# A change to a kernel

A Trainium2 kernel in Tile for eight cores. Each change is traced through the code before it is run; then its result is given, and at the end why.

## The inputs

From the reference program:

~~~python
D_MODEL = 1024
BATCH = 1
SEQ = 256
DEPTH = 2
CHUNK = 64
N_A_LAYERS = DEPTH // 2
N_B_LAYERS = DEPTH - N_A_LAYERS
A_HEADS = 8
A_HEAD_DIM = D_MODEL // A_HEADS
B_HEADS = 16
B_HEAD_DIM = D_MODEL // B_HEADS
LEFT_CHUNKS = 8
BAND = (LEFT_CHUNKS + 1) * CHUNK
REL_MIN = -(CHUNK - 1)
REL_MAX = 256
N_REL = REL_MAX - REL_MIN + 1
ATTN_SCALE = B_HEAD_DIM ** -0.5
N_GROUPS = 4
EXPERTS_PER_GROUP = 8
N_EXPERTS = N_GROUPS * EXPERTS_PER_GROUP
TOP_K = 2
D_EXPERT = 512
MOE_BLOCK = 256
D_PLE = 256
EPS = 1e-6
NEG_INF = -1e30
kernel_name = "yoco_hgrn2_chunkattn_hiermoe"
_drawn_inputs = setup_float32
def setup_float32(seed: int = 0) -> dict:
    key = jax.random.key(0)
    ks = jax.random.split(key, 24)
    f32 = jnp.float32
    D, F, E, G = D_MODEL, D_EXPERT, N_EXPERTS, N_GROUPS
    def nrm(k, shape, scale):
        return jax.random.normal(k, shape, f32) * scale
    def gain(k, shape):
        return 1.0 + 0.05 * jax.random.normal(k, shape, f32)
    return {
        "x": nrm(ks[0], (BATCH, SEQ, D), 1.0),
        "p": nrm(ks[1], (DEPTH, BATCH, SEQ, D_PLE), 1.0),
        "a_w_in": nrm(ks[2], (N_A_LAYERS, D, 4 * D), D ** -0.5),
        "a_lb_logits": nrm(ks[3], (N_A_LAYERS + 1, D), 0.1),
        "a_out_norm": gain(ks[4], (N_A_LAYERS, D)),
        "a_w_o": nrm(ks[5], (N_A_LAYERS, D, D), D ** -0.5),
        "kv_norm": gain(ks[6], (D,)),
        "w_kv": nrm(ks[7], (D, 2 * D), D ** -0.5),
        "b_w_q": nrm(ks[8], (N_B_LAYERS, D, D), D ** -0.5),
        "b_rel_bias": nrm(ks[9], (N_B_LAYERS, B_HEADS, N_REL), 0.5),
        "b_w_o": nrm(ks[10], (N_B_LAYERS, D, D), D ** -0.5),
        "norm_mix": gain(ks[11], (DEPTH, D)),
        "norm_ffn": gain(ks[12], (DEPTH, D)),
        "norm_ple": gain(ks[13], (DEPTH, D)),
        "moe_w_group": nrm(ks[14], (DEPTH, D, G), D ** -0.5),
        "moe_b_group": nrm(ks[15], (DEPTH, G), 0.01),
        "moe_w_expert": nrm(ks[16], (DEPTH, D, E), D ** -0.5),
        "moe_b_expert": nrm(ks[17], (DEPTH, E), 0.01),
        "moe_w_gate": nrm(ks[18], (DEPTH, E, D, F), D ** -0.5),
        "moe_w_up": nrm(ks[19], (DEPTH, E, D, F), D ** -0.5),
        "moe_w_down": nrm(ks[20], (DEPTH, E, F, D), F ** -0.5),
        "ple_w_proj": nrm(ks[21], (DEPTH, D_PLE, D), D_PLE ** -0.5),
        "ple_w_gate": nrm(ks[22], (DEPTH, D, D), D ** -0.5),
        "final_norm": gain(ks[23], (D,)),
    }
def setup_float32(seed=0):
    import zlib
    import numpy as np
    out = dict(_drawn_inputs(seed))
    spreads = {}
    factors = {'kv_norm': 3.638, 'norm_ple': 3.227, 'moe_b_group': 8.0, 'moe_b_expert': 5.076}
    for name, (base, spread) in spreads.items():
        noise = np.random.default_rng([zlib.crc32(name.encode()), seed]).standard_normal(out[name].shape)
        drawn = base * np.exp(spread * noise) if base else spread * noise
        out[name] = __import__('jax').numpy.asarray(drawn.astype(out[name].dtype))
    for name, factor in factors.items():
        out[name] = (out[name] * factor).astype(out[name].dtype)
    return out
def setup_inputs():
    return {k: jnp.asarray(v).astype(jnp.bfloat16) for k, v in setup_float32(0).items()}
~~~

## The kernel

This version passes the check below. Parts that the changes do not touch are left out, as marked.

~~~python
from contextlib import ExitStack
import concourse.bass as bass
from concourse import mybir
AX8 = ("core_a", "core_b", "hbm")
BF = mybir.dt.bfloat16
HF = mybir.dt.float16
FR = mybir.dt.float32r
F32 = mybir.dt.float32
ALU = mybir.AluOpType
AF = mybir.ActivationFunctionType
X = mybir.AxisListType.X
GROUPS = [list(range(8))]
EPS = 1e-6
D = 1024
WBUFS = 28
WARM = (9, 11, 9, 11, 4, 9, 12, 3, 13)
SHARE = {
    "snd": "xs", "rcv": "xn0", "fix": "xs", "snd10": "winf", "snd11": "winq", "rcv10": "winv", "rcv11": "wino", "oQall": "hT0", "wp1": "junk",
    "wq1": "winf", "wk1": "winq", "wv1": "winv", "wg0": "wino", "wob": "woa",
    "p0": "sig", "p0T": "lnf", "pp0": "k0", "pp1": "gc", "x2Q": "eg", "jQa": "l2", "jQb": "l2",
    "eQ": "lnf", "ep0": "so", "x3Q": "rso", "x2T": "xT", "x3T": "xTa", "xTb": "xT", "bias": "S", "sc": "eb", "wn": "hid",
    "x2b": "ki", "x2QT": "sq0", "xmy": "oT0", "tp0": "v0", "oT1": "ki", "kT": "qd", "qT": "t1", "vv": "at", "oQ": "kt",
    "oall": "xb",
}
FLIGHT = 3300.0
def input_shard_spec():
    return {
        "a_lb_logits": (None, AX8),
        "a_out_norm": (None, AX8),
        "a_w_o": (None, None, AX8),
        "b_w_q": (None, None, AX8),
        "b_w_o": (None, None, AX8),
        "b_rel_bias": (None, AX8, None),
        "moe_w_gate": (None, AX8, None, None),
        "moe_w_up": (None, AX8, None, None),
        "moe_w_down": (None, AX8, None, None),
    }
class K:
    def __init__(self, tc, ins, outs, es):
        self.tc, self.nc, self.ins, self.out = tc, tc.nc, ins, outs[0]
# ... lines 41 to 43 left out
        self.ps = es.enter_context(tc.psum_pool(name="ps", bufs=5))
# ... lines 45 to 52 left out
    def uid(self, s):
        self.n += 1
        return f"{s}_{self.n}"
    def c(self, shape, dt, name):
        return self.cp.tile(shape, dt, name=name, tag=SHARE.get(name, name))
    def p1(self, shape, dt=F32):
        return self.ps.tile(shape, dt, name=self.uid("p1"), tag="p1")
    def p2(self, shape, dt=F32):
        return self.ps2.tile(shape, dt, name=self.uid("p2"), tag="p2")
    def w(self, shape, dt, tag):
        return self.wk.tile(shape, dt, name=self.uid(tag), tag=SHARE.get(tag, tag))
    def load(self, out, in_):
        tc = self.tc
        d = self.nc.sync.dma_start(out=out, in_=in_)
        if self.bulk:
            tc.add_manual_dep(d.ins, self.bulk[-1].ins.name, mybir.DependencyInfo(mybir.DependencyClass.NoSync, mybir.DependencyReason.DATA), reason="order")
        n = 1
        for q in out.shape:
            n *= q
        run = out.shape[-1] * 2
        cost = max(n * 2 / 330.0 * (2 if run < 512 else 1), 60.0)
        fly = cost
        for k in range(len(self.bulk) - 1, -1, -1):
            fly += self.cost[k]
            if (fly > FLIGHT and len(self.bulk) - k >= 4) or len(self.bulk) - k >= 8:
                tc.add_manual_dep(d.ins, self.bulk[k].ins.name, mybir.DependencyInfo(mybir.DependencyClass.Sync, mybir.DependencyReason.DATA), reason="flight")
                break
        self.cost.append(cost)
        self.bulk.append(d)
        return d
    def warm(self, after, n):
        if n and self.wps is None:
            self.wps = self.psw.tile([128, 512], F32, name="wps", tag="wps")
        for k in range(n):
            m = self.nc.tensor.matmul(self.wps[:], self.identh[:], self.ktz[:].rearrange("p c t -> p (c t)"), start=True, stop=True)
            if k == 0:
                self.order(after, m)
        return m if n else after
    def mm(self, out, lhsT, rhs, start, stop, **kw):
        return self.nc.tensor.matmul(out, lhsT, rhs, start=start, stop=stop, **kw)
    def tr(self, out, in_):
        n = in_.shape[0]
        idn = self.ident if in_.dtype == BF else self.identh
        return self.nc.tensor.transpose(out, in_, idn[0:n, 0:n])
    def act(self, out, in_, func, **kw):
        a = self.nc.scalar.activation(out, in_, func, **kw)
        if self.tab is not None:
            self.order(self.tab, a)
        return a
    def order(self, a, b):
        self.tc.add_manual_dep(b.ins, a.ins.name, mybir.DependencyInfo(mybir.DependencyClass.NoSync, mybir.DependencyReason.DATA), reason="order")
    def table(self, name, after=None):
        t = self.nc.scalar.preload_act_table_set(name)
        if after is not None:
            self.order(after, t)
        self.tab = t
    def sigm(self, out, in_, scale):
        u = self.w([128, in_.shape[-1]], F32, "sgu%d" % in_.shape[-1])
        self.act(u[:], in_, AF.Exp, scale=scale)
        self.act(u[:], u[:], AF.Ln, bias=1.0)
        self.act(out, u[:], AF.Exp, scale=-1.0)
    def rsqrt(self, out, in_, n):
        t = self.w(list(in_.shape), F32, "rsq%d" % in_.shape[-1])
        self.act(t[:], in_, AF.Ln, scale=1.0 / n, bias=self.epst[0 : in_.shape[0], :])
        self.rs_last = self.act(out, t[:], AF.Exp, scale=-0.5)
    def gather_all(self, dst, src, pat):
        with self.tc.collective(replica_groups=GROUPS, shared_outs=[dst], sems=1) as cc:
            (r,) = cc.sems
            inc = cc.remote_dma_broadcast_einops(dst, src, remote_sem=r, repeat=pat)
            cc.wait_inc(r, inc, acquire=[dst])
    def all_to_all(self, dst, src, pat):
        with self.tc.collective(replica_groups=GROUPS, shared_outs=[dst], sems=1) as cc:
            (r,) = cc.sems
            inc = cc.remote_dma_broadcast_einops(dst, src, remote_sem=r, rearrange=pat)
            cc.wait_inc(r, inc, acquire=[dst])
    def setup(self):
        nc, ins = self.nc, self.ins
# ... lines 130 to 132 left out
        pid = self.pid_sp
        x = self.xs = self.c([128, 2, D], BF, "xs")
        for i in range(2):
            self.load(x[:, i, :], ins["x"][0, 128 * i : 128 * (i + 1), :])
        self.table("natural_log_exp_and_others")
        self.woa = self.c([128, 8, 128], BF, "woa")
        woa = ins["a_w_o"][0].rearrange("(r p) c -> p r c", p=128)
        for h in range(2):
            self.load(self.woa[:, 4 * h : 4 * h + 4, :], woa[:, 4 * h : 4 * h + 4, :])
        rows = self.c([64, 128], BF, "rows")
        nc.vector.memset(rows[:], 0.0)
        def row8(ap, r0, n):
            self.order(self.tab, nc.scalar.dma_start(out=rows[r0 : r0 + n, :], in_=ap))
        row8(ins["norm_mix"][:, :].rearrange("l (r p) -> (l r) p", p=128), 0, 16)
        row8(ins["a_lb_logits"][:, :], 57, 2)
# ... lines 148 to 151 left out
        self.win = []
        for j, nm in ((1, "f"), (0, "q"), (2, "v"), (3, "o")):
            t = self.c([128, 8, 128], BF, "win" + nm)
            self.load(t[:], ins["a_w_in"][0, :, bass.ds(pid * 128 + j * D, 128)].rearrange("(r p) c -> p r c", p=128))
            self.win.append(t)
        self.xcol = self.c([128, 2, 128], BF, "xcol")
        self.wr, self.rb = [], []
        self.router_loads(0)
        c = self.c
        ones = self.ones = c([128, 128], BF, "ones")
        nc.vector.memset(ones[:], 1.0)
        self.epst = c([128, 1], F32, "epst")
        nc.vector.memset(self.epst[:], EPS)
        ident = self.ident = c([128, 128], BF, "ident")
        g.affine_select(out=ident[:], in_=ones[:], pattern=[[-1, 128]], compare_op=ALU.is_equal, fill=0.0, base=0, channel_multiplier=1)
        identh = self.identh = c([128, 128], HF, "identh")
        nc.vector.tensor_copy(identh[:], ident[:])
        onesh = self.onesh = c([128, 128], HF, "onesh")
        nc.vector.memset(onesh[:], 1.0)
        jrev = self.jrev = c([128, 128], BF, "jrev")
        g.affine_select(out=jrev[:], in_=ones[:], pattern=[[1, 128]], compare_op=ALU.is_equal, fill=0.0, base=-127, channel_multiplier=1)
        ust = self.ust = c([128, 128], BF, "ust")
        g.affine_select(out=ust[:], in_=ones[:], pattern=[[1, 128]], compare_op=ALU.is_gt, fill=0.0, base=0, channel_multiplier=-1)
        mbd = self.mbd = c([128, 128], BF, "mbd")
        g.affine_select(out=mbd[:], in_=ones[:], pattern=[[1, 128]], compare_op=ALU.is_ge, fill=0.0, base=0, channel_multiplier=-1)
        nc.vector.memset(mbd[0:64, 64:128], 0.0)
        a01 = self.a01 = c([128, 4, 64], F32, "a01")
        nc.vector.memset(a01[:], 1.0)
        nc.vector.memset(a01[:, :, 0:1], 0.0)
        io = self.iota = c([128, 32], F32, "iota")
        g.iota(io[:], pattern=[[1, 32]], base=-1000, channel_multiplier=0, allow_small_or_imprecise_dtypes=True)
        ktz = self.ktz = c([128, 4, 128], HF, "ktz")
        nc.gpsimd.memset(ktz[:], 0.0)
# ... lines 185 to 188 left out
        E = self.E = c([128, 2, 32], HF, "E")
        nc.vector.memset(E[:], 0.0)
        e16 = c([128, 16], F32, "e16")
        nc.vector.tensor_reduce(e16[:], ident[:].rearrange("p (R a) -> p a R", a=16), axis=X, op=ALU.add)
        nc.vector.tensor_copy(E[:, 0, 0:16], e16[:])
        nc.vector.tensor_copy(E[:, 1, 16:32], e16[:])
        j4 = self.j4 = c([128, 4, 32], F32, "j4")
        j32 = c([128, 32], F32, "j32")
        nc.vector.tensor_reduce(j32[:], ident[:].rearrange("p (j t) -> p t j", j=4), axis=X, op=ALU.add)
        nc.vector.tensor_copy(j4[:], j32[:].unsqueeze(1).to_broadcast([128, 4, 32]))
        pr = self.p1([128, 64], BF)
        self.tr(pr[:], rows[:])
        vec = self.vec = c([128, 64], F32, "vec")
        nc.vector.tensor_copy(vec[:], pr[:])
        self.gmix = [vec[:, 0:8], vec[:, 8:16]]
        self.gffn = [vec[:, 16:24], vec[:, 24:32]]
        self.gple = [vec[:, 32:40], vec[:, 40:48]]
        self.gkv = vec[:, 48:56]
        self.gown = c([128, 2], F32, "gown")
        for l in range(2):
            nc.vector.tensor_copy(self.gown[:, l : l + 1], vec[:, 16 + 8 * l : 24 + 8 * l][:, bass.ds(self.pid_v, 1)])
        self.gq = c([128, 8], F32, "gq")
        nc.vector.tensor_scalar(self.gq[:], vec[:, 8:16], 0.125, None, op0=ALU.mult)
        self.onorm = vec[:, 56:57]
        lb = self.lb = c([128, 4], F32, "lb")
        t = c([128, 2], F32, "lbt")
        nc.vector.tensor_sub(t[:, 0:1], vec[:, 58:59], vec[:, 57:58])
        self.act(t[:, 1:2], t[:, 0:1], AF.Exp)
        self.act(t[:, 1:2], t[:, 1:2], AF.Ln, bias=1.0)
        self.act(lb[:, 0:1], t[:, 1:2], AF.Exp, scale=-1.0)
        nc.vector.tensor_sub(lb[:, 1:2], t[:, 0:1], t[:, 1:2])
        rb = ins["b_rel_bias"][0]
        for h in range(2):
            def win(start, np_, nt):
                a = rb[h, start : start + 1]
                return bass.AP(a.tensor, a.offset, [[1, np_], [1, nt]])
            h0, h1 = self.H[h]
            g.dma_start(out=h0[64:128, :], in_=win(0, 64, 128))
            g.dma_start(out=h0[0:64, 64:128], in_=win(0, 64, 64))
            g.dma_start(out=h1[:], in_=win(64, 128, 128))
    def fold(self, w, g, n, after):
        f = self.nc.gpsimd.tensor_tensor(w.bitcast(HF), w, g.unsqueeze(2).to_broadcast([128, 8, n]), op=ALU.mult)
        self.tc.add_manual_dep(f.ins, after.ins.name, mybir.DependencyInfo(mybir.DependencyClass.Sync, mybir.DependencyReason.DATA), reason="behind the exchange")
    def moe_loads(self, l):
        ins = self.ins
        g, u, d = [], [], []
        for dst, nm in ((g, "moe_w_gate"), (u, "moe_w_up")):
            for k in range(8):
                t = self.wp.tile([128, 4, 512], BF, name=f"{nm}{l}_{k}", tag="w")
# ... lines 238 to 240 left out
        for hf in range(2):
            for f in range(4):
                t = self.wp.tile([128, 4, 512], BF, name=f"wd{l}_{hf}_{f}", tag="w")
# ... lines 244 to 247 left out
    def router_loads(self, l):
        ins = self.ins
        t = self.c([128, 8, 36], BF, f"wr{l}")
        self.load(t[:, :, 0:4], ins["moe_w_group"][l].rearrange("(r p) c -> p r c", p=128))
        self.load(t[:, :, 4:36], ins["moe_w_expert"][l].rearrange("(r p) c -> p r c", p=128))
        self.wr.append(t)
        b = self.c([128, 36], BF, f"rb{l}")
        self.load(b[:, 0:4], ins["moe_b_group"][l, :].partition_broadcast(128))
        self.load(b[:, 4:36], ins["moe_b_expert"][l, :].partition_broadcast(128))
        self.rb.append(b)
    def mid_loads(self):
        nc, ins, pid = self.nc, self.ins, self.pid_sp
        def pk(t, ap):
            ap = ap.rearrange("(r p) c -> p r c", p=128)
            for h in range(2):
                self.load(t[:, 4 * h : 4 * h + 4, :], ap[:, 4 * h : 4 * h + 4, :])
        self.wg0 = self.c([128, 8, 128], BF, "wg0")
        pk(self.wg0, ins["ple_w_gate"][0, :, bass.ds(pid * 128, 128)])
        self.p0 = self.c([128, 2, 256], BF, "p0")
        self.load(self.p0[:], ins["p"][0, 0].rearrange("(i p) k -> p i k", p=128))
        self.wp0 = self.c([128, 2, 128], BF, "wp0")
        self.load(self.wp0[:], ins["ple_w_proj"][0, :, bass.ds(pid * 128, 128)].rearrange("(r p) c -> p r c", p=128))
        self.wqkv = [self.c([128, 8, 128], BF, nm) for nm in ("wq1", "wk1", "wv1")]
        pk(self.wqkv[0], ins["b_w_q"][0])
        pk(self.wqkv[1], ins["w_kv"][:, bass.ds(pid * 128, 128)])
        pk(self.wqkv[2], ins["w_kv"][:, bass.ds(pid * 128 + D, 128)])
        self.wob = self.c([128, 8, 128], BF, "wob")
        pk(self.wob, ins["b_w_o"][0])
        self.router_loads(1)
        self.pm = self.c([32, 256], BF, "pm")
        self.load(self.pm[:], ins["p"][1, 0, bass.ds(pid * 32, 32), :])
        self.wp1 = self.c([128, 2, D], BF, "wp1")
        for k in range(2):
            self.load(self.wp1[:, k, :], ins["ple_w_proj"][1, 128 * k : 128 * (k + 1), :])
    def mid_pre0(self, after):
        nc = self.nc
        self.fold(self.wg0[:], self.gple[0], 128, after)
        pt = self.p1([128, 2, 256], BF)
        for i in range(2):
            for k in range(2):
                self.tr(pt[:, k, 128 * i : 128 * (i + 1)], self.p0[:, i, 128 * k : 128 * (k + 1)])
        p0T = self.c([128, 2, 256], BF, "p0T")
        nc.vector.tensor_copy(p0T[:], pt[:])
        pp = self.p1([128, 256])
        for k in range(2):
            self.mm(pp[:], self.wp0[:, k, :], p0T[:, k, :], k == 0, k == 1)
        self.pp0 = self.c([128, 256], F32, "pp0")
        self.act(self.pp0[:], pp[:], AF.Copy)
        self.fold(self.wqkv[0][:], self.gq, 128, after)
    def mid_pre1(self, after):
        nc = self.nc
        self.fold(self.wqkv[1][:], self.gkv, 128, after)
        self.fold(self.wqkv[2][:], self.gkv, 128, after)
        self.bias = self.c([128, 2, 3, 128], BF, "bias")
        for h in range(2):
            pb = self.p1([128, 3, 128])
            for blk, j in ((0, 0), (1, 1), (2, 0)):
                self.mm(pb[:, blk, :], self.H[h][j][:], self.jrev[:], True, True)
            if h:
                self.act(self.bias[:, h], pb[:], AF.Copy)
            else:
                nc.vector.tensor_copy(self.bias[:, h], pb[:])
        pmt = self.p1([128, 2, 32], BF)
        for k in range(2):
            self.tr(pmt[:, k, :], self.pm[:, 128 * k : 128 * (k + 1)])
        self.pmT = self.c([128, 2, 32], BF, "pmT")
        nc.vector.tensor_copy(self.pmT[:], pmt[:])
    def tail_loads(self):
        ins, nc = self.ins, self.nc
        self.wg1 = []
        for qr in range(4):
            t = self.wp.tile([128, 2, D], BF, name=f"wg1_{qr}", tag="w")
            for q in range(2):
                r = 2 * qr + q
                self.load(t[:, q, :], ins["ple_w_gate"][1, 128 * r : 128 * (r + 1), :])
            self.wg1.append(t)
        self.fnQ = self.c([128, 256], BF, "fnQ")
        for j in range(4):
            self.load(self.fnQ[32 * j : 32 * (j + 1), :], ins["final_norm"][256 * j : 256 * (j + 1)].partition_broadcast(32))
    def tail_pre(self, after):
        pp = self.p1([128, 256])
        for k in range(2):
            for j in range(4):
                m = self.mm(pp[32 * j : 32 * (j + 1), :], self.pmT[:, k, :], self.wp1[:, k, 256 * j : 256 * (j + 1)], k == 0, k == 1)
                self.order(after, m)
        self.pp1 = self.c([128, 256], F32, "pp1")
        self.nc.vector.tensor_copy(self.pp1[:], pp[:])
    def hgrn(self):
        nc, c = self.nc, self.c
        xs = self.xs
        ss = c([128, 2], F32, "ss0")
        junk = c([128, 2, D], BF, "junk")
        self.act(junk[:, 0, :], xs[:, 0, :], AF.Square, accum_out=ss[:, 0:1])
        nc.vector.scalar_tensor_tensor(junk[:, 1, :], xs[:, 1, :], 1.0, xs[:, 1, :], op0=ALU.mult, op1=ALU.mult, accum_out=ss[:, 1:2])
        rs = c([128, 2], F32, "rs0")
        self.rsqrt(rs[:], ss[:], D)
        xn = c([128, 2, D], HF, "xn0")
        hT = c([128, 8, 256], HF, "hT0")
        for i in range(2):
            nc.vector.tensor_scalar(xn[:, i, :], xs[:, i, :], rs[:, i : i + 1], None, op0=ALU.mult)
            pt = self.p1([128, 8, 128], HF)
            for r in range(8):
                self.tr(pt[:, r, :], xn[:, i, 128 * r : 128 * (r + 1)])
            hi = hT[:, :, 128 * i : 128 * (i + 1)]
            nc.vector.tensor_tensor(hi[:, 0:5, :], pt[:, 0:5, :], self.gmix[0][:, 0:5].unsqueeze(2).to_broadcast([128, 5, 128]), op=ALU.mult)
            for r in range(5, 8):
                self.act(hi[:, r, :], pt[:, r, :], AF.Copy, scale=self.gmix[0][:, r : r + 1])
        wf, wq, wv, wo = self.win
        def projT(w):
            p = self.p1([128, 256])
            for r in range(8):
                self.mm(p[:], w[:, r, :], hT[:, r, :], r == 0, r == 7)
            return p
        pf = projT(wf)
        pq = projT(wq)
# ... lines 363 to 368 left out
        z = c([128, 256], F32, "sig")
        nc.vector.tensor_scalar(z[:], pf[:], -80.0, None, op0=ALU.max)
        u = c([128, 256], F32, "k0")
        self.act(u[:], z[:], AF.Exp, scale=-1.0)
# ... lines 373 to 398 left out
        at = c([128, 2, 128], HF, "at")
        for i in range(2):
            sl = slice(128 * i, 128 * (i + 1))
            self.mm(pa[:, i, :], ki[:, sl], qd[:, sl], True, True)
        nc.vector.tensor_tensor(at[:], pa[:], self.mbd[:].unsqueeze(1).to_broadcast([128, 2, 128]), op=ALU.mult)
        pP = self.p1([128, 3, 128])
        for ch in range(3):
            self.mm(pP[:, ch, :], self.ktz[:, ch, :], v[:, ch // 2, :], True, True)
        S = c([128, 3, 128], F32, "S")
        Sb = c([128, 3, 128], FR, "Sb")
        nc.vector.tensor_copy(S[:, 0, :], pP[:, 0, :])
        for ch in (1, 2):
            nc.vector.scalar_tensor_tensor(S[:, ch, :], S[:, ch - 1, :], eg[:, ch, 63:64], pP[:, ch, :], op0=ALU.mult, op1=ALU.add)
        self.act(Sb[:], S[:], AF.Copy)
        pO = self.p1([128, 256])
        for i in range(2):
            self.mm(pO[:, 128 * i : 128 * (i + 1)], v[:, i, :], at[:, i, :], True, False)
            for h in range(2):
                ch = 2 * i + h
                if ch:
                    self.mm(pO[:, 64 * ch : 64 * ch + 64], Sb[:, ch - 1, :], qd[:, 64 * ch : 64 * ch + 64], False, h == 1)
        so = c([128, 256], F32, "so")
        self.sigm(so[:], po[:], -1.0)
        nc.vector.tensor_tensor(so[:], po[:], so[:], op=ALU.mult)
        sq = c([128, 256], HF, "sq0")
        self.act(sq[:], pO[:], AF.Square)
        pss = self.p1([128, 256])
        self.mm(pss[:], self.ones[:], sq[:], True, True)
        rso = c([128, 256], F32, "rso")
        self.rsqrt(rso[:], pss[:], 128)
        t1 = c([128, 256], F32, "t1")
        nc.vector.scalar_tensor_tensor(t1[:], pO[:], self.onorm, so[:], op0=ALU.mult, op1=ALU.mult)
        oT = c([128, 256], HF, "oT0")
        nc.vector.tensor_tensor(oT[:], t1[:], rso[:], op=ALU.mult)
        nc.vector.tensor_copy(self.xcol[:], self.xs[:, :, bass.ds(self.pid_v * 128, 128)])
        px = self.p1([128, 256], BF)
        for i in range(2):
            self.tr(px[:, 128 * i : 128 * (i + 1)], self.xcol[:, i, :])
        self.xT = c([128, 256], F32, "xT")
        nc.vector.tensor_copy(self.xT[:], px[:])
        return oT
    def share_x(self, xT, name, gain=None, warm=0):
        nc, c = self.nc, self.c
        pay = c([128, 258], HF, "pay" + name)
        if gain is None:
            self.act(pay[:, 0:256], xT[:], AF.Copy)
        else:
            self.act(pay[:, 0:256], xT[:], AF.Copy, scale=gain)
        sq = self.w([128, 256], HF, "sqs")
        nc.vector.tensor_tensor(sq[:], xT[:], xT[:], op=ALU.mult)
        pp = self.p1([128, 2])
        for i in range(2):
            m = self.mm(pp[:, i : i + 1], sq[:, 128 * i : 128 * (i + 1)], self.onesh[:, 0:1], True, True)
        self.paid = nc.vector.tensor_copy(pay[:, 256:258].bitcast(BF), pp[:])
        xall = self.wk.tile([128, 8, 258], HF, name="xall" + name, tag="xall" + "ab"[self.n_x % 2])
        self.n_x += 1
        self.gather_all(xall[:], pay[:], "R p f -> S p R f")
        self.warmed = self.warm(m, warm)
        ss = c([128, 2], F32, "ssx" + name)
        nc.vector.tensor_reduce(ss[:], xall[:, :, 256:258].bitcast(BF).rearrange("p r i -> p i r"), axis=X, op=ALU.add)
        rs = c([128, 2], F32, "rsx" + name)
        self.rsqrt(rs[:], ss[:], D)
        return xall, rs
    def spread(self, rs, warm=0):
        v = self.nc.vector
        dg = self.w([128, 2, 128], HF, "dg")
        for i in range(2):
            v.tensor_scalar(dg[:, i, :], self.identh[:], rs[:, i : i + 1], None, op0=ALU.mult)
        p = self.p1([128, 256])
        m = self.mm(p[:], self.onesh[:], dg[:].rearrange("p i t -> p (i t)"), True, True)
        self.warm(m, warm)
        rb = self.w([128, 256], F32, "rsb")
        self.act(rb[:], p[:], AF.Copy)
        return rb
    def out_proj(self, oT, wo, xT, name, after=None, warm=0):
        nc, c = self.nc, self.c
        oall = self.wk.tile([128, 8, 256], HF, name="oall" + name, tag="xb")
        self.gather_all(oall[:], oT[:], "R p f -> S p R f")
        self.warm(after, warm)
        p = self.p1([128, 256])
        for r in range(8):
            self.mm(p[:], wo[:, r, :], oall[:, r, :], r == 0, r == 7)
        xn = c([128, 256], F32, "xT" + name)
        nc.vector.tensor_tensor(xn[:], p[:], xT[:], op=ALU.add)
        return xn
    def moe(self, l, xall, rs, wts, warm=0):
        nc, c, w = self.nc, self.c, self.w
# ... lines 486 to 490 left out
        xb = self.wk.tile([128, 2, D], HF, name=f"xb{l}", tag="xb")
# ... lines 492 to 516 left out
        pp = self.p1([128, 3, 4])
# ... lines 518 to 529 left out
        most = w([128, 1], mybir.dt.int32, "most")
# ... lines 531 to 542 left out
        E = mybir.EngineType
# ... lines 544 to 556 left out
        last = self.act(ld[:], ld[:], AF.Exp)
        M = w([128, 2, 32], F32, "M")
# ... lines 559 to 572 left out
        last = self.act(eb[:], pG[:], AF.Silu)
# ... lines 574 to 594 left out
        Y = w([128, 2, 512], HF, "Y")
# ... lines 596 to 603 left out
    def overflow(self):
        l, flag, xall, rs, pos, gmy = self.spill
        nc, ins = self.nc, self.ins
        v = nc.vector
        buf = [self.cp.tile([128, 4, 512], BF, name=f"ova{l}", tag="hT0"), self.wk.tile([128, 4, 512], BF, name=f"ovb{l}", tag="xb")]
# ... lines 609 to 612 left out
        hT = self.wk.tile([128, 4, 128], HF, name=f"ovh{l}", tag="rsq256")
        yf = self.wk.tile([128, 2, 512], HF, name=f"ovy{l}", tag="eb")
# ... lines 615 to 618 left out
        with self.tc.If(flag > 0, preferred_fallthrough_block=False):
            v.tensor_copy(perm[:, :, 0:64].rearrange("p i (s a) -> p i s a", s=4), self.identh[:].rearrange("p (s i a) -> p i s a", s=4, i=2))
            v.scalar_tensor_tensor(gov[:], pos[:], -968.0, gmy[:], op0=ALU.is_ge, op1=ALU.mult)
            with self.tc.For_i(0, 4, hint_engines=()) as e:
                for i in range(2):
# ... lines 624 to 647 left out
                    if l == 0:
                        for b in range(8):
                            self.tr(pT[:, b, :], yv[:, 128 * b : 128 * (b + 1)])
                        v.tensor_tensor(self.fix[:, :, sl], self.fix[:, :, sl], pT[:], op=ALU.add)
                    else:
                        lo = slice(64 * i, 64 * i + 64)
                        for j in range(2):
                            for hf in range(2):
                                fx = self.fix[lo, j, 512 * hf : 512 * (hf + 1)]
                                self.mm(pG[lo, :], perm[:, j, 0:64], yf[:, hf, :], True, True)
                                v.tensor_tensor(fx, fx, pG[lo, :], op=ALU.add)
    def combine0(self, halves, xT, warm=0):
        nc, c = self.nc, self.c
        snd = c([128, 8, 256], HF, "snd")
        for hf, (Y, selT) in enumerate(halves):
            for u in range(2):
                p = self.p1([128, 2, 256])
                q = 4 * hf + 2 * u
                for j in range(2):
                    b = 256 * u + 128 * j
                    self.mm(p[:, j, :], self.identh[:], self.fix[:, q + j, :], True, False)
                    m = self.mm(p[:, j, :], Y[:, b : b + 128], selT[:].rearrange("p i t -> p (i t)"), False, True)
                if u:
                    last = self.act(snd[:, q : q + 2, :], p[:], AF.Copy)
                else:
                    last = nc.vector.tensor_copy(snd[:, q : q + 2, :], p[:])
        rcv = c([128, 8, 256], HF, "rcv")
        self.all_to_all(rcv[:], snd[:], "R p S f -> S p R f")
        self.mid_pre0(self.warm(m, warm))
        p = self.p1([128, 256])
        for r in range(8):
            self.mm(p[:], self.identh[:], rcv[:, r, :], r == 0, r == 7)
        x2 = c([128, 256], F32, "x2T")
        nc.vector.tensor_tensor(x2[:], p[:], xT[:], op=ALU.add)
        return x2
    def ple0(self, x2, warm=(0, 0)):
        nc, c = self.nc, self.c
        xall, rs = self.share_x(x2, "p0", warm=warm[0])
        self.mid_pre1(self.warmed)
        pz = self.p1([128, 256])
        for r in range(8):
            self.mm(pz[:], self.wg0[:, r, :].bitcast(HF), xall[:, r, 0:256], r == 0, r == 7)
        self.table("sigmoid_and_others", self.rs_last)
        rb = self.spread(rs, warm[1])
        e = c([128, 256], F32, "ep0")
        nc.vector.tensor_tensor(e[:], pz[:], rb[:], op=ALU.mult)
        last = self.act(e[:], e[:], AF.Sigmoid)
        self.table("natural_log_exp_and_others", last)
        nc.vector.tensor_tensor(e[:], e[:], self.pp0[:], op=ALU.mult)
        x3 = c([128, 256], F32, "x3T")
        nc.vector.tensor_tensor(x3[:], e[:], x2[:], op=ALU.add)
        return x3
    def attn(self, xall, rs, warm=0):
        nc, c = self.nc, self.c
        v = nc.vector
        wq, wk, wv = self.wqkv
        rb = None
        qk = []
        for w, nm in ((wk, "kT"), (wq, "qT")):
            p = self.p1([128, 256])
            for r in range(8):
                self.mm(p[:], w[:, r, :].bitcast(HF), xall[:, r, 0:256], r == 0, r == 7)
            if rb is None:
                rb = self.spread(rs)
            t = c([128, 256], HF, nm)
            v.tensor_tensor(t[:], p[:], rb[:], op=ALU.mult)
            qk.append(t)
        kT, qT = qk
        ps = self.p2([128, 2, 512])
        for i in range(2):
            for h in range(2):
                sl = slice(64 * h, 64 * h + 64)
                self.mm(ps[:, h, 128 * i : 128 * i + 128 * (i + 1)], qT[sl, 128 * i : 128 * (i + 1)], kT[sl, 0 : 128 * (i + 1)], True, True)
        pv = self.p1([128, 2, 128])
        vv = c([128, 2, 128], HF, "vv")
        for i in range(2):
            for r in range(8):
                m = self.mm(pv[:, i, :], xall[:, r, 128 * i : 128 * (i + 1)], wv[:, r, :].bitcast(HF), r == 0, r == 7)
        self.warm(m, warm)
        for i in range(2):
            self.act(vv[:, i, :], pv[:, i, :], AF.Copy, scale=rs[:, i : i + 1])
        bias = self.bias[:].rearrange("p h b t -> p h (b t)")
        sc = self.w([128, 2, 384], F32, "sc")
        mx = self.w([128, 2, 2], F32, "mx")
        sm = self.w([128, 2, 2], F32, "sm")
        wn = self.w([128, 2, 384], HF, "wn")
        wT = c([128, 2, 3, 128], HF, "wT")
        po = self.p1([128, 256])
        oT = c([128, 256], HF, "oT1")
        for i in range(2):
            cs = slice(128 * i, 128 * i + 128 * (i + 1))
            for h in range(2):
                v.tensor_tensor_reduce(sc[:, h, cs], ps[:, h, cs], bias[:, h, cs], scale=-1.0, scalar=3e38, op0=ALU.add, op1=ALU.min, accum_out=mx[:, i, h : h + 1])
                self.act(sc[:, h, cs], sc[:, h, cs], AF.Exp, scale=-1.0, bias=mx[:, i, h : h + 1], accum_out=sm[:, i, h : h + 1])
            v.reciprocal(sm[:, i, :], sm[:, i, :])
            pw = self.p1([128, 2, i + 1, 128], HF)
            for h in range(2):
                v.tensor_scalar(wn[:, h, cs], sc[:, h, cs], sm[:, i, h : h + 1], None, op0=ALU.mult)
                for sb in range(i + 1):
                    self.tr(pw[:, h, sb, :], wn[:, h, 128 * (i + sb) : 128 * (i + sb + 1)])
            v.tensor_copy(wT[:, :, i : 2 * i + 1, :], pw[:])
            for h in range(2):
                for sb in range(i + 1):
                    self.av = self.mm(po[64 * h : 64 * h + 64, 128 * i : 128 * (i + 1)], vv[:, sb, 64 * h : 64 * h + 64], wT[:, h, i + sb, :], sb == 0, sb == i)
            self.act(oT[:, 128 * i : 128 * (i + 1)], po[:, 128 * i : 128 * (i + 1)], AF.Copy)
        return oT
    def tail(self, halves, xT, warm=0):
        nc, c = self.nc, self.c
# ... lines 756 to 758 left out
        with self.tc.collective(replica_groups=GROUPS, shared_outs=[r[:] for r in rcv], sems=2) as cc:
            incs = []
            for hf, (Y, selT) in enumerate(halves):
                snd = c([128, 2, 512], HF, f"snd1{hf}")
                for i in range(2):
                    p = self.p1([128, 512])
                    self.mm(p[:], self.identh[:], fix[:, i, 512 * hf : 512 * (hf + 1)], True, False)
                    m = self.mm(p[:], selT[:, i, :], Y, False, True)
                    if i:
                        self.act(snd[:, i, :], p[:], AF.Copy)
                    else:
                        v.tensor_copy(snd[:, i, :], p[:])
                incs.append(cc.remote_dma_broadcast_einops(rcv[hf][:], snd[:], remote_sem=cc.sems[hf], rearrange="R (S a) i f -> S (R a) i f"))
            for hf in range(2):
                cc.wait_inc(cc.sems[hf], incs[hf], acquire=[rcv[hf][:]])
        self.warm(m, warm)
        px = self.p1([128, 256])
        for i in range(2):
            for j in range(4):
                self.mm(px[32 * j : 32 * j + 32, :], self.E[:, i, :], rcv[j // 2][:, i, 256 * (j % 2) : 256 * (j % 2) + 256], i == 0, i == 1)
        x2b = c([128, 256], HF, "x2b")
        v.tensor_copy(x2b[:], px[:])
        x2 = px
        def rstd(x, nm):
            s = c([128, 1], F32, "sQ" + nm)
            jk = c([128, 256], F32, "jQ" + nm)
            self.act(jk[:], x, AF.Square, accum_out=s[:])
            p = self.p1([128, 1])
            self.mm(p[:], self.j4[:].rearrange("p j t -> p (j t)"), s[:], True, True)
            r = c([128, 1], F32, "rQ" + nm)
            self.rsqrt(r[:], p[:], D)
            return r
        rs = rstd(x2[:], "a")
        pt = self.p1([128, 2, 128], HF)
        xT = c([128, 2, 4, 32], HF, "x2QT")
        gp = self.gple[1].rearrange("p (j h) -> p h j", h=2)
        for h in range(2):
            self.tr(pt[:, h, :], x2b[:, 128 * h : 128 * (h + 1)])
        v.tensor_tensor(xT[:].rearrange("p h j t -> p (h j) t"), pt[:].rearrange("p h (j t) -> p (h j) t", j=4), self.gpl1[:].unsqueeze(2).to_broadcast([128, 8, 32]), op=ALU.mult)
        pz = self.p1([128, 256])
        for r in range(8):
            for j in range(4):
                self.mm(pz[32 * j : 32 * j + 32, :], xT[:, r % 2, r // 2, :], self.wg1[r // 2][:, r % 2, 256 * j : 256 * j + 256], r == 0, r == 7)
        self.table("sigmoid_and_others", self.rs_last)
        e = c([128, 256], F32, "eQ")
        last = self.act(e[:], pz[:], AF.Sigmoid, scale=rs[:])
        self.table("natural_log_exp_and_others", last)
        v.tensor_tensor(e[:], e[:], self.pp1[:], op=ALU.mult)
        x3 = c([128, 256], F32, "x3Q")
        v.tensor_tensor(x3[:], e[:], x2[:], op=ALU.add)
        rf = rstd(x3[:], "b")
        oall = c([128, 8, 256], BF, "oQall")
        dst = self.out[0].rearrange("(r t) (j f) -> j t r f", r=8, j=4)
        with self.tc.collective(replica_groups=GROUPS, shared_outs=[oall[:]], sems=2) as cc:
            o = c([128, 256], BF, "oQ")
            v.scalar_tensor_tensor(o[:], x3[:], rf[:], self.fnQ[:], op0=ALU.mult, op1=ALU.mult)
            incs = []
            for h in range(2):
                ps = slice(64 * h, 64 * h + 64)
                incs.append(cc.remote_dma_broadcast_einops(oall[ps], o[ps], remote_sem=cc.sems[h], repeat="R p f -> S p R f"))
            for h in range(2):
                cc.wait_inc(cc.sems[h], incs[h], acquire=[oall[64 * h : 64 * h + 64]])
        for j in range(4):
            eng = (nc.sync, nc.scalar)[j % 2]
            eng.dma_start(out=dst[j], in_=oall[32 * j : 32 * j + 32])
    def run(self):
        nc, c = self.nc, self.c
        self.setup()
        w0 = self.moe_loads(0)
        self.gpl1 = c([128, 8], F32, "gpl1")
        nc.vector.tensor_copy(self.gpl1[:].rearrange("p (h j) -> p h j", h=2), self.gple[1].rearrange("p (j h) -> p h j", h=2))
        oT = self.hgrn()
        xT = self.out_proj(oT, self.woa, self.xT, "a")
        xall, rs = self.share_x(xT, "m0", self.gown[:, 0:1])
        halves = self.moe(0, xall, rs, w0)
        halves = iter(halves)
        first = next(halves)
        self.mid_loads()
        w1 = self.moe_loads(1)
        W = WARM
        x2 = self.combine0(self.again(first, halves), xT, W[0])
        x3 = self.ple0(x2, W[1:3])
        xall, rs = self.share_x(x3, "a1", warm=W[3])
        oT = self.attn(xall, rs, W[4])
        self.tail_pre(self.av)
        xT = self.out_proj(oT, self.wob, x3, "b", self.av, W[5])
        xall, rs = self.share_x(xT, "m1", self.gown[:, 1:2], W[6])
        xp = c([128, 2, 128], HF, "xmy")
        nc.vector.tensor_copy(xp[:].rearrange("p i (s a) -> p i s a", s=8), xT[:].rearrange("p (s i a) -> p i s a", s=8, i=2))
        self.fix = c([128, 2, D], HF, "fix")
        nc.gpsimd.memset(self.fix[:], 0.0)
        px = self.p1([128, 2, 128], HF)
        for i in range(2):
            self.tr(px[:, i, :], xp[:, i, :])
        nc.vector.tensor_copy(self.fix[:, :, bass.ds(self.pid_v * 128, 128)], px[:])
        self.tail_loads()
        self.tail(self.moe(1, xall, rs, w1, W[7]), xT, W[8])
    @staticmethod
    def again(first, rest):
        yield first
        yield from rest
def kernel(tc, ins, outs):
    with ExitStack() as es:
        K(tc, ins, outs, es).run()
~~~

## The check

Each version is built for the chip and then run in the instruction-level simulator with its race detector on. The run must end, and the outputs must be finite and agree with the reference within bounds. A version can fail by a data race, a semaphore race, a deadlock, NaN or inf, wrong values, a read of memory that it has not written, or a refusal by the build. The simulator fills memory that was never written with NaN and refuses most reads of bytes that still belong to an earlier tile. Tile gives a tile its slot at its first write; tiles of one tag take their slots in the order in which the code first writes them, while other ready work may be reordered; a deadlock over slots is found when the kernel is built.

## Change 1, to the kernel above

~~~diff
--- before.py
+++ after.py
@@ -276,9 +276,6 @@
         self.router_loads(1)
         self.pm = self.c([32, 256], BF, "pm")
         self.load(self.pm[:], ins["p"][1, 0, bass.ds(pid * 32, 32), :])
-        self.wp1 = self.c([128, 2, D], BF, "wp1")
-        for k in range(2):
-            self.load(self.wp1[:, k, :], ins["ple_w_proj"][1, 128 * k : 128 * (k + 1), :])
     def mid_pre0(self, after):
         nc = self.nc
         self.fold(self.wg0[:], self.gple[0], 128, after)
@@ -314,6 +311,9 @@
         nc.vector.tensor_copy(self.pmT[:], pmt[:])
     def tail_loads(self):
         ins, nc = self.ins, self.nc
+        self.wp1 = self.c([128, 2, D], BF, "wp1")
+        for k in range(2):
+            self.load(self.wp1[:, k, :], ins["ple_w_proj"][1, 128 * k : 128 * (k + 1), :])
         self.wg1 = []
         for qr in range(4):
             t = self.wp.tile([128, 2, D], BF, name=f"wg1_{qr}", tag="w")
@@ -771,7 +771,7 @@
                 incs.append(cc.remote_dma_broadcast_einops(rcv[hf][:], snd[:], remote_sem=cc.sems[hf], rearrange="R (S a) i f -> S (R a) i f"))
             for hf in range(2):
                 cc.wait_inc(cc.sems[hf], incs[hf], acquire=[rcv[hf][:]])
-        self.warm(m, warm)
+        self.tail_pre(self.warm(m, warm))
         px = self.p1([128, 256])
         for i in range(2):
             for j in range(4):
@@ -780,21 +780,25 @@
         v.tensor_copy(x2b[:], px[:])
         x2 = px
         def rstd(x, nm):
-            s = c([128, 1], F32, "sQ" + nm)
+            sq = c([128, 1], F32, "sQ" + nm)
             jk = c([128, 256], F32, "jQ" + nm)
-            self.act(jk[:], x, AF.Square, accum_out=s[:])
+            if nm == "a":
+                self.act(jk[:], x, AF.Square, accum_out=sq[:])
+            else:
+                v.scalar_tensor_tensor(jk[:], x, 1.0, x, op0=ALU.mult, op1=ALU.mult, accum_out=sq[:])
             p = self.p1([128, 1])
-            self.mm(p[:], self.j4[:].rearrange("p j t -> p (j t)"), s[:], True, True)
+            m = self.mm(p[:], self.j4[:].rearrange("p j t -> p (j t)"), sq[:], True, True)
+            if nm == "a":
+                self.order(turned, m)
             r = c([128, 1], F32, "rQ" + nm)
             self.rsqrt(r[:], p[:], D)
             return r
-        rs = rstd(x2[:], "a")
         pt = self.p1([128, 2, 128], HF)
         xT = c([128, 2, 4, 32], HF, "x2QT")
-        gp = self.gple[1].rearrange("p (j h) -> p h j", h=2)
         for h in range(2):
-            self.tr(pt[:, h, :], x2b[:, 128 * h : 128 * (h + 1)])
+            turned = self.tr(pt[:, h, :], x2b[:, 128 * h : 128 * (h + 1)])
         v.tensor_tensor(xT[:].rearrange("p h j t -> p (h j) t"), pt[:].rearrange("p h (j t) -> p (h j) t", j=4), self.gpl1[:].unsqueeze(2).to_broadcast([128, 8, 32]), op=ALU.mult)
+        rs = rstd(x2[:], "a")
         pz = self.p1([128, 256])
         for r in range(8):
             for j in range(4):
@@ -809,15 +813,15 @@
         rf = rstd(x3[:], "b")
         oall = c([128, 8, 256], BF, "oQall")
         dst = self.out[0].rearrange("(r t) (j f) -> j t r f", r=8, j=4)
-        with self.tc.collective(replica_groups=GROUPS, shared_outs=[oall[:]], sems=2) as cc:
+        with self.tc.collective(replica_groups=GROUPS, shared_outs=[oall[:]], sems=4) as cc:
             o = c([128, 256], BF, "oQ")
             v.scalar_tensor_tensor(o[:], x3[:], rf[:], self.fnQ[:], op0=ALU.mult, op1=ALU.mult)
             incs = []
-            for h in range(2):
-                ps = slice(64 * h, 64 * h + 64)
+            for h in range(4):
+                ps = slice(32 * h, 32 * h + 32)
                 incs.append(cc.remote_dma_broadcast_einops(oall[ps], o[ps], remote_sem=cc.sems[h], repeat="R p f -> S p R f"))
-            for h in range(2):
-                cc.wait_inc(cc.sems[h], incs[h], acquire=[oall[64 * h : 64 * h + 64]])
+            for h in range(4):
+                cc.wait_inc(cc.sems[h], incs[h], acquire=[oall[32 * h : 32 * h + 32]])
         for j in range(4):
             eng = (nc.sync, nc.scalar)[j % 2]
             eng.dma_start(out=dst[j], in_=oall[32 * j : 32 * j + 32])
@@ -840,7 +844,6 @@
         x3 = self.ple0(x2, W[1:3])
         xall, rs = self.share_x(x3, "a1", warm=W[3])
         oT = self.attn(xall, rs, W[4])
-        self.tail_pre(self.av)
         xT = self.out_proj(oT, self.wob, x3, "b", self.av, W[5])
         xall, rs = self.share_x(xT, "m1", self.gown[:, 1:2], W[6])
         xp = c([128, 2, 128], HF, "xmy")
~~~

### Trace

1. The hunks in order.
   - `mid_loads`: the `wp1` tile (`SHARE` tag "junk", [128, 2, 1024] BF) and its two loads are removed.
   - `tail_loads`: the same tile and loads are inserted ahead of the four `wg1` tiles (pool `wp`, tag "w").
   - `tail`: `self.warm(m, warm)` becomes `self.tail_pre(self.warm(m, warm))`, which takes a "p1" PSUM tile `pp` and writes `pp1` (tag "gc").
   - `rstd`: `s` is renamed `sq`. Call "b" squares with `scalar_tensor_tensor`. Call "a" orders its matmul after `turned`.
   - `rs = rstd(x2[:], "a")` moves below the `xT` multiply, and `gp` is deleted.
   - The final collective goes from 2 slices of 64 partitions to 4 of 32, with `sems=4`.
   - `run`: `self.tail_pre(self.av)` is removed.

2. Does every read of `wp1` still have a writer in front? `run` calls `self.tail_loads()` and then `self.tail(self.moe(1, ...))`. `tail_pre` is now reached only inside `tail`, so `self.wp1` is bound and both loads are issued first. The loops give k=0 rows 0..127 into `wp1[:, 0, :]` and k=1 rows 128..255 into `wp1[:, 1, :]`. `tail_pre` reads columns 0..255 up to 768..1023 of each k, which are all written. Tile tracks the read after the DMA.

3. Can the new place of the load jam over tag "junk"? The printed holders are `junk` in `hgrn` and then `wp1`. `junk` is only the elementwise output of the two square instructions, so it is released early in `hgrn`. Sizes match: 2*1024*2 = 4096 bytes per partition. `wp1` is now held from `tail_loads` through `moe(1)`. Some tile tags in `moe` and `overflow` are left out; every printed one (hT0, xb, rsq256, eb) differs from "junk" and "gc".

4. Can the load chain form a cycle? `load` ties each DMA behind `self.bulk[-1]` with NoSync and behind one DMA 4 to 8 places earlier with Sync.
   - The predecessors of `wp1` are the last layer-1 expert loads. The printed loops make 16 gate and up tiles plus 8 down tiles, so 24 per layer.
   - With `WBUFS = 28`, layer 1's 24 tiles are indices 24..47: 24..27 take free slots and 28..47 take those of layer 0's tiles 0..19.
   - `wg1`, indices 48..51, takes tiles 20..23. All of them belong to layer 0, which finishes before `combine0`.
   - Nothing in the chain waits for `tail_pre`. It closes.

5. Does moving `tail_pre` starve its other inputs or a consumer? `pmT` is written in `mid_pre1` under its own tag, and no printed line reuses it. `pp1` is first read at `v.tensor_tensor(e[:], e[:], self.pp1[:], op=ALU.mult)`, after the `tail_pre` call. Its tag "gc" was last used by an `hgrn` buffer, and `pp1` is [128, 256] F32 as before. `self.av` is still set in `attn` and still passed to `out_proj`.

6. What does `tail_pre` receive? `W[8]` is 13, and `warm` then returns the last of 13 matmuls into `wps`. Each of the 8 matmuls in `tail_pre` gets a NoSync edge from it. It is an earlier instruction on the same engine, so the edge points forward. The Trainium skill's PSUM page states that `first_mm` clears bits per bank and 32-partition quadrant. With k=0, j=0..3 the start flag lands in four different quadrants, and with k=1 each quadrant accumulates its own partial. No group clears another.

7. Do the five "p1" slots still cycle? After the four `snd` tiles, which are released by their copies, the order is `pp`, `px`, `pt`, `p` of rstd "a", `pz`, `p` of rstd "b".
   - `px` is held until the `x3` addition. `pz` is read by the Sigmoid, ahead of that addition.
   - The sixth tile needs one slot back. `pp` is freed by its copy into `pp1`, which waits on no later "p1" tile. `pt` is freed by the `xT` multiply.
   - At most five are live, and no holder waits on its successor.

8. Is `turned` bound when `rstd` uses it? It is a name of `tail` captured by the closure. The transpose loop assigns it at h=0 and h=1, and the first call of `rstd` now follows that loop. The "b" call skips the `order` line. The edge makes the fp32 `j4` matmul follow the h=1 transpose. That transpose needs only `x2b` and `identh`, never `sq`, so no cycle arises. The local `m` inside `rstd` does not touch the outer one.

9. Does the later `rs` break a reader or the activation tables? The first reader is `scale=rs[:]` in the Sigmoid, after the call. `self.table("sigmoid_and_others", self.rs_last)` also follows it, so `rs_last` is rstd "a"'s final Exp, and Square, Ln and Exp stay on the earlier table. In "b" the remaining Ln and Exp are ordered after the reload. `gp` has no printed reader, since the multiply uses `self.gpl1`.

10. Is the new VectorE square legal and correct? Inputs are `x3[:]` twice, F32 in SBUF, both starting at partition 0, so the two-quadrant hazard does not apply. The output `jk` is F32 in SBUF, and `accum_out` is [128, 1] F32. The form matches the `hgrn` line that builds `ss[:, 1:2]`, whose value feeds `rsqrt` as a sum of squares, so the accumulator sums. `x` in PSUM twice would be illegal on VectorE, but "a" (PSUM `px`) stays on ScalarE. `jQa` and `jQb` share tag "l2", and the first is dead after its Square. The cross-engine wait from `sq` to the matmul is Tile's.

11. Do four semaphores cover the broadcast? Slices are h=0: 0..31, h=1: 32..63, h=2: 64..95, h=3: 96..127. Each `o[ps]` goes to `oall[ps]` of every core, at rank R's [256] columns. Each uses `cc.sems[h]` once and is waited for by `incs[h]` on that same semaphore, so no wait can be met by another's increment. `acquire` covers all 128 partitions over the four waits. The four output DMAs read `oall[32 * j : 32 * j + 32]`, exactly one acquired slice each. `o` is written whole before any send. The skill puts 256 semaphores on a core, and two more are a small addition; the collective's internal limit is not printed.

12. Weighing. No fault was found in lifetimes, slots, order edges, operand rules or semaphore counts. The riskiest new access is `tail_pre` reading `wp1` in `tail` after its late load; `self.tail_loads()` standing before `self.tail(...)` in `run`, with the tag "junk" long free, closes it. The remaining doubt lies in unseen tags of `moe` and `overflow`. The forecast is a pass.

Verdict before the run: it passes the check (chance of passing: 88 in 100).

### Result

The version passed the check.

## Why change 1 passed

A near version was refused by the build:

~~~text
AssertionError: scalar_tensor_tensor: in0 and in1 cannot both be in PSUM; an instruction reads at most one non-scalar input from PSUM (copy one to SBUF first)
~~~

From that version to this one (the hunks that bear on the fault; 16 others are left out):

~~~diff
--- before.py
+++ after.py
@@ -786,15 +783,20 @@
             sq = c([128, 1], F32, "sQ" + nm)
             jk = c([128, 256], F32, "jQ" + nm)
-            v.scalar_tensor_tensor(jk[:], x, 1.0, x, op0=ALU.mult, op1=ALU.mult, accum_out=sq[:])
+            if nm == "a":
+                self.act(jk[:], x, AF.Square, accum_out=sq[:])
+            else:
+                v.scalar_tensor_tensor(jk[:], x, 1.0, x, op0=ALU.mult, op1=ALU.mult, accum_out=sq[:])
             p = self.p1([128, 1])
-            self.mm(p[:], self.j4[:].rearrange("p j t -> p (j t)"), sq[:], True, True)
+            m = self.mm(p[:], self.j4[:].rearrange("p j t -> p (j t)"), sq[:], True, True)
+            if nm == "a":
+                self.order(turned, m)
             r = c([128, 1], F32, "rQ" + nm)
-            self.rsqrt(r[:], p[:])
+            self.rsqrt(r[:], p[:], D)
             return r
         pt = self.p1([128, 2, 128], HF)
         xT = c([128, 2, 4, 32], HF, "x2QT")
         for h in range(2):
-            m = self.tr(pt[:, h, :], x2b[:, 128 * h : 128 * (h + 1)])
-        t = v.tensor_tensor(xT[:].rearrange("p h j t -> p (h j) t"), pt[:].rearrange("p h (j t) -> p (h j) t", j=4), self.gpl1[:].unsqueeze(2).to_broadcast([128, 8, 32]), op=ALU.mult)
+            turned = self.tr(pt[:, h, :], x2b[:, 128 * h : 128 * (h + 1)])
+        v.tensor_tensor(xT[:].rearrange("p h j t -> p (h j) t"), pt[:].rearrange("p h (j t) -> p (h j) t", j=4), self.gpl1[:].unsqueeze(2).to_broadcast([128, 8, 32]), op=ALU.mult)
         rs = rstd(x2[:], "a")
         pz = self.p1([128, 256])
~~~

The change could most easily have broken in `rstd`, where the sum of squares moves to VectorE. The helper serves two operands in different memories. Call "a" gets `x2[:]`, and `x2 = px` is a PSUM tile from `self.p1([128, 256])`. Call "b" gets `x3[:]`, an SBUF tile from `c`.

`scalar_tensor_tensor` takes `x` as both tensor inputs. The line `if nm == "a":` sends the PSUM operand to `self.act(jk[:], x, AF.Square, accum_out=sq[:])`, which has one tensor input, and leaves VectorE only the SBUF one.

The near version has the VectorE line without that branch, so call "a" passes `px` as in0 and in1. The build refused it: "in0 and in1 cannot both be in PSUM". The message does not name the call, but in the printed lines only call "a" fits: the other `scalar_tensor_tensor` lines whose operands' tiles are printed read at most one from PSUM, and the `gov` line in `overflow`, whose `pos` and `gmy` are allocated in left-out lines, stands in the passing kernel too.

The rule is in the message and on the Trainium skill's PSUM page: a VectorE instruction may take at most one tensor input from PSUM. The page adds that trn2 reads the second as zeros and reports no error. On a chip the sum would then be 0 (not run).

The trace in hindsight. The forecast was right. Step 10 decided it: it separated PSUM `px` from SBUF `x3` and named the rule, though step 12 ranked `wp1` as riskier.

Step 4 does not hold in "layer 0, which finishes before `combine0`": `first = next(halves)` draws one half, and `self.again(first, halves)` draws the other inside `combine0`. If `moe` is a generator, as `again` suggests (its last lines are left out), that half is also computed there. It is drawn before `tail_loads` either way, so the step's conclusion stands.

Step 3's "every printed one (hT0, xb, rsq256, eb)" omits the tags "most", "M" and "Y"; none is "junk".

Steps 3, 4 and 5 rested partly on left-out lines (`moe` and `overflow` tags, `moe_loads`, the "gc" buffer). The pass settles, for the build and simulator, the doubt over unseen tags and `sems=4`.

To carry over. When a square or product moves to a two-input VectorE instruction in a helper with several callers, check for each call whether both inputs come from PSUM.
